# A change to a kernel

A Trainium2 kernel in raw Bass. Each change is traced through the code before it is run; then its result is given, and at the end why.

## The inputs

From the reference program:

~~~python
D_MODEL = 1024
BATCH = 1
SEQ = 256
DEPTH = 2
GRID_W = 64
CTX_LEN = 256
EPS = 1e-6
MIX_WIDTH = D_MODEL
FOURIER_WIDTH = MIX_WIDTH // 4
N_FOURIER_HEADS = 4
FOURIER_HEAD_DIM = FOURIER_WIDTH // N_FOURIER_HEADS
POOL_WIDTH = MIX_WIDTH // 4
POOL_WINDOWS = (2, 4, 8, 16)
POOL_GROUP_DIM = POOL_WIDTH // len(POOL_WINDOWS)
ATTN_WIDTH = MIX_WIDTH // 2
HEAD_DIM = 128
N_Q_HEADS = ATTN_WIDTH // HEAD_DIM
N_KV_HEADS = 2
Q_PER_KV = N_Q_HEADS // N_KV_HEADS
KV_WIDTH = N_KV_HEADS * HEAD_DIM
ROPE_HALF = HEAD_DIM // 2
ROPE_THETA = 10000.0
Q_BLOCK = 128
F_OFF = 0
P_OFF = F_OFF + FOURIER_WIDTH
Q_OFF = P_OFF + POOL_WIDTH
K_OFF = Q_OFF + ATTN_WIDTH
V_OFF = K_OFF + KV_WIDTH
IN_WIDTH = V_OFF + KV_WIDTH
N_EXPERTS = 16
EC_CAPACITY_FACTOR = 2
EXPERT_FF = D_MODEL
CHUNK = 64
D_RWKV = D_MODEL // 2
RWKV_HEAD = 64
RWKV_HEADS = D_RWKV // RWKV_HEAD
LORA_W = 64
LORA_A = 64
LORA_V = 32
LORA_G = 160
RWKV_GN_EPS = 64e-5
D_MLSTM = D_MODEL // 2
MLSTM_HEADS = 4
CONV_W = 4
def setup_inputs(seed=0):
    out = dict(first_inputs(seed))
    for name, value in second_inputs(seed + 1).items():
        if name != "x":
            out[name + "_2"] = value
    return out
def setup_inputs(seed=0):
    import zlib
    import numpy as np
    out = dict(_drawn_inputs(seed))
    spreads = {}
    factors = {'norm1_g': 6.621,
     'norm2_g': 4.078,
     'q_norm_g': 8.0,
     'k_norm_g': 8.0,
     'rw_w_up_2': 3.898,
     'rw_a0_2': 3.094,
     'rw_k_k_2': 197.382,
     'rw_gn_w_2': 58.832,
     'rw_gn_b_2': 129.879,
     'vres_bias_2': 200.0,
     'ml_conv_b_2': 8.0,
     'ml_i_bias_2': 200.0,
     'ml_norm_w_2': 52.93,
     'ffn1_norm_2': 8.0,
     'rw_k_a_2': 3.926,
     'rw_r_k_2': 4.021,
     'vres_down_2': 8.0,
     'vres_up_2': 8.0,
     'ffn2_norm_2': 8.0}
    for name, (base, spread) in spreads.items():
        noise = np.random.default_rng([zlib.crc32(name.encode()), seed]).standard_normal(out[name].shape)
        drawn = base * np.exp(spread * noise) if base else spread * noise
        out[name] = __import__('jax').numpy.asarray(drawn.astype(out[name].dtype))
    for name, factor in factors.items():
        out[name] = (out[name] * factor).astype(out[name].dtype)
    return out
~~~

## The kernel

This version passes the check below. Parts that the changes do not touch are left out, as marked.

~~~python
from contextlib import ExitStack
import numpy as np
import concourse.bass as bass
from concourse import mybir
F32 = mybir.dt.float32
ALU = mybir.AluOpType
ACT = mybir.ActivationFunctionType
AX = mybir.AxisListType
P = 128
D = 1024
KC = D // P
SEQ = 256
# ... lines 13 to 28 left out
TILE = KC * 512
# ... lines 30 to 33 left out
class Signal:
    def __init__(self, nc, ctx, name):
        self.h = ctx.enter_context(nc.semaphore(name))
        self.base = self.count = 0
    def at(self, n):
        return self.base + n
class Steps:
    def __init__(self, eng, order):
        self.eng, self.order = eng, order
    def go(self, ins):
        ins.then_inc(self.order.h, 1)
        self.order.count += 1
    def settle(self):
        if self.order.count > 0:
            self.eng.wait_ge(self.order.h, self.order.count)
    def __call__(self, ins):
        self.go(ins)
        self.settle()
class Core:
    def __init__(self, nc, ctx):
        self.nc = nc
        self.signals = []
        def sig(name):
            s = Signal(nc, ctx, name)
            self.signals.append(s)
            return s
        self.landed = [sig(f"weights_landed_{k}") for k in range(SLOTS + 4)]
        self.used = sig("weights_used")
        self.loaded = sig("small_loads_landed")
        self.stored = sig("output_stored")
        self.pe = sig("matmuls_ready")
        self.pe2 = sig("down_products_ready")
        self.dve = sig("vector_ready")
        self.dve2 = sig("vector_copies_ready")
        self.act = sig("scalar_ready")
        self.act2 = sig("scalar_copies_ready")
        self.pool = sig("tokens_staged")
        self.dve_order = sig("vector_order")
        self.act_order = sig("scalar_order")
        self.fresh = sig("residual_chunk_ready")
        self.scaled = sig("gained_chunk_ready")
        self.squared = sig("chunk_squared")
        self.summed = sig("squares_summed")
        self.mean = sig("mean_square_ready")
        self.turned = sig("mean_square_inverted")
        self.rooted = sig("inverse_rms_ready")
# ... lines 80 to 85 stand in the diff
        self.shifted = sig("chunk_shifted")
        self.delayed = sig("neighbour_scaled")
        self.cleared = sig("shift_buffers_cleared")
        self.convolved = sig("convolution_begun")
        self.tapped = sig("convolution_summed")
        self.silus = sig("convolution_activated")
        self.gated = sig("gate_rows_ready")
        self.logged = sig("gate_rows_logged")
        self.gatecol = sig("gate_columns_turned")
        self.colread = sig("gate_columns_read")
        self.bent = sig("low_rank_inputs_ready")
        self.lowrank = sig("low_rank_products")
        self.lowread = sig("low_rank_read")
        self.vturned = sig("values_turned")
        self.kept = sig("head_output_kept")
        self.scored = sig("head_scores")
        self.decayed = sig("head_decay_ready")
        self.decays = sig("head_decay_exponents")
        self.weighed = sig("head_weights_ready")
        self.headed = sig("head_products")
        self.opened = sig("output_gate_ready")
        self.residual = sig("value_residual_products")
        self.lowered = sig("value_residual_scaled")
        self.valued = sig("values_ready")
        self.normed = sig("heads_normalized")
        self.vrooted = sig("head_deviation_ready")
        self.hturned = sig("heads_turned")
        self.prep = sig("keys_prepared")
        self.prepared = sig("keys_exponents")
        self.headsum = sig("head_sums")
        self.rotated = sig("rotary_products")
        self.rotread = sig("rotary_products_read")
        self.spread = sig("inverse_rms_spread")
        self.beside = sig("branch_b_products")
        self.besideread = sig("branch_b_weighed")
        self.chosen = sig("chosen_tokens_ready")
        self.shared = sig("token_shares_ready")
        self.gathered = sig("tokens_gathered")
        self.staged = sig("expert_inputs_ready")
        self.remained = sig("remaining_tokens_gathered")
        self.remread = sig("remaining_inputs_ready")
        self.given = sig("shares_turned_and_read")
        self.scattered = sig("expert_outputs_scattered")
# ... lines 129 to 132 left out
        self.toksquared = sig("tokens_squared")
# ... lines 134 to 153 left out
    def end(self):
        for s in self.signals:
            s.base = s.count
    def mark(self, ins, s):
        ins.then_inc(s.h, 1)
        s.count += 1
    def load(self, eng, loads, signal=None):
        signal = self.loaded if signal is None else signal
        for place, src in loads:
            eng.dma_start(place, src).then_inc(signal.h, 16)
            signal.count += 16
    def all_loaded(self, eng):
        eng.wait_ge(self.loaded.h, self.loaded.count)
# ... lines 167 to 185 left out
    def issue(self, sp, n):
        width, s = self.tiles[n]
        first = width // 2 if n in self.split else width
        sp.dma_start(self.slot(n)[:, 0:first], s[:, 0:first]).then_inc(self.landed[self.home[n]].h, 16)
        if first < width:
            sp.dma_start(self.slot(n)[:, first:width], s[:, first:width]).then_inc(self.rest.h, 16)
            self.rest.count += 16
# ... lines 193 to 195 left out
    def refill(self, sp, n0, count):
        for n in range(n0, n0 + count):
# ... lines 198 to 209 left out
class Norm:
    def __init__(self, K, X, H, sq, gain, source, eps=EPS):
        self.K, self.X, self.H, self.sq, self.gain, self.source, self.eps = K, X, H, sq, gain, source, eps
        self.fresh, self.given = 0, 0
        self.sum, self.var, self.r = K.tmp[:, 0:SEQ], K.tmp[:, SEQ:2 * SEQ], K.tmp[:, 2 * SEQ:3 * SEQ]
    def refresh(self, v, c):
        K, x = self.K, self.X[:, c, :]
# ... lines 217 to 226 left out
        K = self.K
        v.wait_ge(K.fresh.h, self.fresh_at(c))
        K.mark(v.tensor_scalar(self.H[:, c, :], self.X[:, c, :], self.gain[:, c:c + 1], None, ALU.mult), K.scaled)
    def vector_early(self, v, gains):
        K = self.K
# ... lines 232 to 234 left out
        v.wait_ge(K.fresh.h, K.fresh.count)
# ... lines 236 to 239 left out
        v.wait_ge(K.fresh.h, K.fresh.count)
        self.fresh, self.given = 3, 2 if gains else 0
        if gains:
            v.wait_ge(K.scaled.h, K.scaled.count)
# ... lines 244 to 255 left out
    def scalar_head(self, a_):
        K = self.K
        for c in range(KC):
            a_.wait_ge(K.fresh.h, self.fresh_at(c))
            K.mark(a_.activation(self.sq[:, c, :], self.X[:, c, :], ACT.Square), K.squared)
    def vector_sum(self, v, st, here=True):
        K, sq = self.K, self.sq
# ... lines 263 to 268 left out
        K = self.K
# ... lines 270 to 272 left out
        K = self.K
# ... lines 274 to 277 left out
        K = self.K
# ... lines 279 to 289 left out
def ada_pick(K, pe, rows, bank, at, first, last):
    for j in range(4):
        m = pe.matmul(K.PS[:, bank, at + 2 * j:at + 2 * j + 2], rows[:, j * P:(j + 1) * P], K.pick,
                      start=first and j == 0, stop=last and j == 3, skip_group_check=True)
# ... lines 294 to 296 left out
def heads_project_stage(K, R, H, n, ada, bias, gain, ga, sil, cT, squares, rows, groups, loads, zero, x, sizes, gains, sq, turned, stat, first):
    nc, n0, tiles = K.nc, K.eaten, len(groups)
    n1 = n0 + 4
    one_more = 1 if first else 0
    BANKS, SUMS, ROTATED, SPREAD = 5, 5, 6, (7, 5)
    ADA, PICKED, TOKEN, SCALE = 5, 7, 0, 4
    halves = ((0, 4), (4, 8))
    shift = ada[:, 0:KC, :]
    token = K.tmp[:, 512:520]
    heads = NQ + NKV
    cols = [(h, t) for h in range(heads) for t in range(sizes[h] // P)]
    nc_, nq = len(cols), NQ * sizes[0] // P
    jobs = [job for group in groups for job in group]
    with nc.Block() as block:
        @block.sync
        def _(sp):
            K.refill(sp, n0, tiles + 4)
        place_of, ordinary = [], 0
        for t, group in enumerate(groups):
            for j in range(len(group)):
                ordinary += j < len(group) - 1
                place_of.append((t, j == len(group) - 1, ordinary))
        def made(eng, c):
            t, last, count = place_of[c]
            if last:
                eng.wait_ge(K.used.h, n1 + t + 1)
            else:
                eng.wait_ge(K.pe.h, K.pe.at(count))
        def made_head(eng, h):
            eng.wait_ge(K.dve.h, K.dve.at(h + 1))
        def one(pe, job, c, k, w):
            if job[0] == "f":
                _, col, place, m_ = job
                return pe.matmul(K.PS[:, c % BANKS, 0:m_], w[:, k, col * P:(col + 1) * P], H[:, k, 0:m_], start=k == 0, stop=k == KC - 1)
            _, col, cols, tile, place = job
            return pe.matmul(K.PS[:, c % BANKS, 0:cols], H[:, k, tile * P:(tile + 1) * P], w[:, k, col:col + cols],
                             start=k == 0, stop=k == KC - 1)
        def rotate(pe, h0, count):
            for j in range(count):
                pe.wait_ge(K.scaled.h, K.scaled.at(h0 + j + 1))
                m = pe.matmul(K.PS[:, ROTATED + j // 2, (j % 2) * SEQ:(j % 2 + 1) * SEQ], K.rotT, x[:, h0 + j, 0:SEQ],
                              start=j % 2 == 0, stop=j % 2 == 1, skip_group_check=True)
            K.mark(m, K.rotated)
        @block.tensor
        def _(pe):
            def pick(t, place):
                pe.wait_ge(K.rowread.h, K.rowread.at(place + 1))
# ... lines 344 to 349 stand in the diff
                    m = pe.matmul(K.PS[g:g + 32, SCALE, :], K.ones[:, 0:32], squares[:, k, :], start=k < 4, stop=k >= 4, skip_group_check=True,
                                  tile_position=(0, g))
                K.mark(m, K.summed)
            def sums_turned():
                pe.wait_ge(K.sumread.h, K.sumread.at(1))
                for t in range(4):
                    m = pe.matmul(K.PS[:, TOKEN, t:t + 1], K.tmp[:, t * P:(t + 1) * P], K.ones[:, 0:1], start=t == 0, stop=t == 3,
                                  skip_group_check=True)
                K.mark(m, K.summed)
            def scale_spread():
                pe.wait_ge(K.tokroot.h, K.tokroot.at(1))
                for t in range(4):
                    m = pe.matmul(K.PS[:, SCALE, t * P:(t + 1) * P], token[:, 4 + t:5 + t].broadcast_to([P, P]), K.ident,
                                  start=t == 0, stop=t == 3, skip_group_check=True)
                K.mark(m, K.tokspread)
            def conditioned(t):
                K.arrived(pe, n0 + t)
                K.mark(ada_product(K, pe, sil, n0 + t, ADA + t), K.used)
            squares_summed()
            if first:
                pe.wait_ge(K.act2.h, K.act2.at(1))
            conditioned(0)
            sums_turned()
            conditioned(1)
            pe.wait_ge(K.rowread.h, K.rowread.at(1))
            ada_pick(K, pe, rows[:, 0:512], PICKED, 0, True, False)
            scale_spread()
            K.mark(pick(2, 1), K.picked)
            K.arrived(pe, n0 + 2)
            w = K.slot(n0 + 2).rearrange("p (k f) -> p k f", k=KC)
            for k in range(KC):
                pe.wait_ge(K.even.h, K.even.at(k + 1))
                pe.wait_ge(K.odd.h, K.odd.at(k + 1))
                for c, job in enumerate(groups[0]):
                    if k == 3 and c == 2:
                        K.mark(pick(3, 3), K.picked)
                    m = one(pe, job, c, k, w)
                    if k == KC - 1:
                        if place_of[c][1]:
                            m.then_inc(K.used.h, 3)
                            K.used.count += 3
                        else:
                            K.mark(m, K.pe)
                if k == 1:
                    K.arrived(pe, n0 + 3)
                    K.mark(ada_product(K, pe, sil, n0 + 3, ADA), K.adadone)
                if k == 2:
                    pick(1, 2)
                    K.arrived(pe, n0 + 4)
                    K.mark(ada_product(K, pe, sil, n0 + 4, ADA + 1), K.adadone)
            c = len(groups[0])
            for t in range(1, tiles):
                K.arrived(pe, n1 + t)
                w = K.slot(n1 + t).rearrange("p (k f) -> p k f", k=KC)
                for job in groups[t]:
                    if c >= BANKS:
                        pe.wait_ge(K.dve.h, K.dve.at(c - BANKS + 1))
                    if job[0] == "a":
                        m = ada_product(K, pe, sil, n1 + t, c % BANKS)
                    elif job[0] == "p":
                        pe.wait_ge(K.dve.h, K.dve.at(jobs.index(("a", job[1])) + 1))
                        m = ada_pick(K, pe, job[1], c % BANKS, 0, True, True)
                    else:
                        for k in range(KC):
                            m = one(pe, job, c, k, w)
                    K.mark(m, K.used if place_of[c][1] else K.pe)
                    if c == 8:
                        for i, (h, t_) in enumerate(cols):
                            if t_ == 0:
                                pe.wait_ge(K.squared.h, K.squared.at(h + 1))
                            m = pe.matmul(K.PS[:, SUMS, i:i + 1], sq[:, h, t_ * P:(t_ + 1) * P], K.ones[:, 0:1], start=i == 0,
                                          stop=i == nc_ - 1, skip_group_check=True)
                        K.mark(m, K.mean)
                    if c == 9:
                        rotate(pe, 0, NQ)
                    if c == 11:
                        pe.wait_ge(K.rotread.h, K.rotread.at(1))
                        rotate(pe, NQ, NKV)
                    if c == 13:
                        pe.wait_ge(K.rooted.h, K.rooted.at(1))
                        for j in range(NKV):
                            for t_ in range(4):
                                i = nq + 4 * j + t_
                                m = pe.matmul(K.PS[:, SPREAD[j], t_ * P:(t_ + 1) * P], stat[:, i:i + 1].broadcast_to([P, P]), K.ident,
                                              start=t_ == 0, stop=t_ == 3, skip_group_check=True)
                            K.mark(m, K.spread)
                    c += 1
        @block.scalar
        def _(a_):
# ... lines 439 to 449 stand in the diff
                K.mark(a_.activation(token[:, 4:8], token[:, 0:4], ACT.Sqrt), K.tokroot)
            a_.wait_ge(K.used.h, n0 + 1)
            row(0)
            root()
            a_.wait_ge(K.used.h, n0 + 2)
            row(1)
            for k in range(KC):
                for s, done in enumerate((K.even, K.odd)):
                    here = H[:, k, s * SEQ:(s + 1) * SEQ]
                    a_.wait_ge(K.tokscaled.h, K.tokscaled.at(2 * k + s + 1))
                    K.mark(a_.activation(here, here, ACT.Identity, bias=shift[:, k, s:s + 1]), done)
                if k == 3:
                    for t in range(2):
                        a_.wait_ge(K.adadone.h, K.adadone.at(t + 1))
                        row(2 + t)
            a_.wait_ge(K.dve2.h, K.dve2.at(1 + one_more))
            K.load(a_, loads)
            for h in range(heads):
                made_head(a_, h)
                K.mark(a_.activation(sq[:, h, 0:sizes[h]], x[:, h, 0:sizes[h]], ACT.Square), K.squared)
                K.mark(a_.activation(x[:, h, 0:sizes[h]], x[:, h, 0:sizes[h]], ACT.Copy, scale=gains[h]), K.scaled)
            a_.wait_ge(K.turned.h, K.turned.at(1))
            K.mark(a_.activation(stat[:, 0:nc_], stat[:, 32:32 + nc_], ACT.Sqrt), K.rooted)
        @block.vector
        def _(v):
            st = Steps(v, K.dve_order)
            def rotary(h0, count):
                v.wait_ge(K.scaled.h, K.scaled.at(h0 + count))
                one = turned[:, 0:count, :]
                K.mark(v.tensor_tensor(one, K.PS[:, ROTATED:ROTATED + count // 2, :].rearrange("p b (c t) -> p (b c) t", c=2),
                                       bc(K.sin, 1, count), ALU.mult), K.rotread)
                st(v.tensor_tensor(x[:, h0:h0 + count, 0:SEQ], x[:, h0:h0 + count, 0:SEQ], bc(K.cos, 1, count), ALU.mult))
                v.wait_ge(K.rotread.h, K.rotread.count)
                st(v.tensor_tensor(x[:, h0:h0 + count, 0:SEQ], x[:, h0:h0 + count, 0:SEQ], one, ALU.add))
            if first:
                K.mark(v.memset(sil, 0.0), K.dve2)
                v.wait_ge(K.tokens.h, K.tokens.count)
                K.mark(v.tensor_tensor(squares[:, 0:4, :], R[:, 0:4, :], R[:, 0:4, :], ALU.mult), K.toksquared)
            v.wait_ge(K.summed.h, K.summed.at(1))
            K.mark(v.tensor_copy(K.tmp[:, 0:512], K.PS[:, SCALE, :]), K.sumread)
# ... lines 490 to 495 stand in the diff
                st(v.tensor_tensor(ga[:, a:b, :], columns_of(K, PICKED, 16 + 2 * a, 16 + 2 * b), bc(bias[:, KC + a:KC + b], 2, 2), ALU.add))
                st(v.tensor_scalar(ga[:, a:b, :], ga[:, a:b, :], 1.0, None, ALU.add))
                st(v.tensor_tensor(ga[:, a:b, :], ga[:, a:b, :], bc(gain[:, a:b], 2, 2), ALU.mult))
                if part == 0:
                    v.wait_ge(K.tokspread.h, K.tokspread.at(1))
                for k in range(a, b):
                    for s in range(2):
                        here = slice(s * SEQ, (s + 1) * SEQ)
# ... lines 504 to 509 stand in the diff
                    m = v.tensor_copy(job[2], K.PS[:, c % BANKS, 0:job[3]])
                elif job[0] == "t":
                    m = v.tensor_copy(job[4], K.PS[:, c % BANKS, 0:job[2]])
                elif job[0] == "a":
                    m = v.tensor_copy(job[1], K.PS[:, c % BANKS, :])
                else:
                    m = v.tensor_tensor(job[2], columns_of(K, c % BANKS, 0, 8), bc(job[3], 2, 2), ALU.add)
                K.mark(m, K.dve)
                if c == 9:
                    v.wait_ge(K.mean.h, K.mean.at(1))
                    st(v.tensor_scalar(stat[:, 0:nc_], K.PS[:, SUMS, 0:nc_], 1.0 / HD, EPS, ALU.mult, ALU.add))
                    K.mark(v.reciprocal(stat[:, 32:32 + nc_], stat[:, 0:nc_]), K.turned)
                if c == 11:
                    v.wait_ge(K.rotated.h, K.rotated.at(1))
                    rotary(0, NQ)
                if c == 13:
                    v.wait_ge(K.rotated.h, K.rotated.at(2))
                    rotary(NQ, NKV)
                if c == 15:
                    for j in range(NKV):
                        v.wait_ge(K.spread.h, K.spread.at(j + 1))
                        st(v.tensor_tensor(x[:, NQ + j, :], x[:, NQ + j, :], K.PS[:, SPREAD[j], :], ALU.mult))
                    st(v.tensor_scalar(stat[:, 0:nq], stat[:, 0:nq], float(HD) ** -0.5, None, ALU.mult))
            v.wait_ge(K.dve.h, K.dve.at(len(jobs)))
    K.eaten += tiles + 4
    K.end()
def attention_stage(K, q, k, v_, jobs, prob, probT, stat, rms, mix, sil, rows, NA, sums, fp, pt, W, scr, streams):
    nc, n0 = K.nc, K.eaten
    n = len(jobs)
    PRODUCT, PICKED = 6, 7
    G = scr[:, 0:2 * 512].rearrange("p (i f) -> p i f", i=2)
    Y = scr[:, 1024:1024 + 512].rearrange("p (c t) -> p c t", c=2)
    Dp = scr[:, 1536:1536 + 512].rearrange("p (c t) -> p c t", c=2)
    def pieces(i):
        return range((i - NA) * 8 * streams // (n - NA), (i - NA + 1) * 8 * streams // (n - NA)) if i >= NA else ()
    def scale(i):
        h, qt, k0, kt = jobs[i]
        at = h * (q.shape[2] // P) + qt
        return rms[:, at:at + 1]
    def maxed(i):
        return K.dve.at(3 * i if i else 1)
    def shifted(i):
        return K.dve.at(3 * i + 1 if i else 2)
    def inverted(i):
        return K.dve.at(3 * i + 5 if i + 1 < n else 3 * n)
    with nc.Block() as block:
        @block.tensor
        def _(pe):
            def scores(i):
                h, qt, k0, kt = jobs[i]
                if i >= 2:
                    pe.wait_ge(K.dve.h, inverted(i - 2))
                K.mark(pe.matmul(K.PS[:, i % 2, 0:kt * P], q[:, h, qt * P:(qt + 1) * P],
                                 k[:, h // 2, k0:k0 + kt * P], start=True, stop=True), K.pe)
            def piece(j):
# ... lines 565 to 570 stand in the diff
                    pe.wait_ge(K.mixread.h, K.mixread.at(j - 1))
                if step in (0, 1):
                    for c in range(2):
                        m = pe.matmul(bank[:, c * 256:(c + 1) * 256], fp[:, c, s * SEQ + step * P:s * SEQ + (step + 1) * P],
                                      K.dft_d, start=c == 0, stop=c == 1, skip_group_check=True)
                elif step in (2, 3):
                    for o in range(2):
                        g = 2 * (step - 2) + o
                        for t in range(TT):
                            m = pe.matmul(bank[64 * o:64 * o + 64, 0:SEQ], pt[:, s * TT + t, g * 64:(g + 1) * 64],
                                          W["pool_m"][:, t, g, :], start=t == 0, stop=t == TT - 1, tile_position=(0, 64 * o))
                elif step in (4, 5):
                    c = step - 4
                    for t in range(TT):
                        for part in range(2):
                            m = pe.matmul(bank[:, 0:SEQ], G[:, t, c * 256 + part * P:c * 256 + (part + 1) * P],
                                          W["dft_n"][:, t, part, :], start=t + part == 0, stop=t + part == 2)
                elif step == 6:
                    for c in range(2):
                        m = pe.matmul(bank[:, c * 256:(c + 1) * 256], W["pool"][:, c, :], Dp[:, c, :],
                                      start=c == 0, stop=c == 1, skip_group_check=True)
                else:
                    pe.wait_ge(K.mixread.h, K.mixread.at(8 * s + 6))
                    for o in range(2):
                        for c in range(2):
                            m = pe.matmul(bank[:, o * 256:(o + 1) * 256], W["fourier"][:, c, o * P:(o + 1) * P], Y[:, c, :],
                                          start=o + c == 0, stop=o + c == 2, skip_group_check=True)
                K.mark(m, K.mixed)
            scores(0)
            scores(1)
            for i in range(n):
                h, qt, k0, kt = jobs[i]
                if i < NA:
                    K.arrived(pe, n0 + i)
                    if i >= 1:
                        pe.wait_ge(K.even.h, K.even.at(i))
                    K.mark(ada_product(K, pe, sil, n0 + i, PRODUCT), K.used)
                    if i >= 1:
                        ada_pick(K, pe, rows[:, (i - 1) % 2, :], PICKED, 8 * (i - 1), i == 1, False)
                pe.wait_ge(K.act2.h, K.act2.at(2 * i + 1))
                if i >= 2:
                    pe.wait_ge(K.act2.h, K.act2.at(2 * (i - 2) + 2))
                for j in range(kt):
                    m = pe.transpose(K.PS[:, 2 + i % 2, j * P:(j + 1) * P], prob[:, i % 2, j * P:(j + 1) * P], K.ident)
# ... lines 615 to 617 left out
                pe.wait_ge(K.act2.h, K.act2.at(2 * i + 2))
# ... lines 619 to 683 left out
        def _(a_):
# ... lines 685 to 691 left out
            def normalized(i):
                kt = jobs[i][3]
                a_.wait_ge(K.dve.h, inverted(i))
                K.mark(a_.activation(prob[:, i % 2, 0:kt * P], prob[:, i % 2, 0:kt * P], ACT.Copy,
                                     scale=stat[:, i, 3:4]), K.act2)
            exponents(0)
            normalized(0)
            for i in range(n):
# ... lines 700 to 703 left out
                K.mark(a_.activation(probT[:, i % 2, 0:kt * P], K.PS[:, 2 + i % 2, 0:kt * P], ACT.Copy), K.act2)
                if i + 1 < n:
                    normalized(i + 1)
            a_.wait_ge(K.act2.h, K.act2.at(2 * n))
# ... lines 708 to 722 left out
def choose(K, st, v, M, S, g, codes):
# ... lines 724 to 729 left out
    v.wait_ge(K.chosen.h, K.chosen.count)
# ... lines 731 to 734 left out
def mix_route_stage(K, mix, R, streams, ada, norm2, bias, sil, rows, wr, wr2, M):
    nc, n0, S = K.nc, K.eaten, streams
# ... lines 737 to 739 left out
    ssq = K.tmp[:, 0:8 * nt].rearrange("p (t c) -> p t c", c=KC)
    ms, r, mx, sm = (K.tmp[:, 32 + 4 * i:32 + 4 * i + nt] for i in range(4))
    lg = K.tmp[:, 48:48 + nt * NE].rearrange("p (t e) -> p t e", e=NE)
    low = K.tmp[0:2, 112:112 + NE]
    top = K.tmp[0:S * NE, 160:192].rearrange("p (j m) -> p j m", m=8)
    work, place, code = (K.tmp[0:S * NE, 256 * j:256 * j + 256] for j in (1, 2, 3))
    idle = K.tmp[:, 128:129]
    LG, PR, TURN = K.PS[:, 6, :], K.PS[:, 7, :], 384
    fold, chosen = K.tmp[:, 192:192 + S * NE].rearrange("p (s e) -> p s e", e=NE), K.tmp[:, 256:512]
# ... lines 749 to 752 left out
    with nc.Block() as block:
# ... lines 754 to 757 left out
        def _(pe):
            def side(c):
# ... lines 760 to 763 left out
                if c >= 2:
                    pe.wait_ge(K.act2.h, K.act2.at(c - 1))
                for t in range(nt):
                    m = pe.transpose(K.PS[:, 4 + c % 2, t * P:(t + 1) * P], R[:, c, t * P:(t + 1) * P], K.ident)
                K.mark(m, K.turned)
                if c % together == together - 1:
                    for d in range(c - together + 1, c + 1):
                        for s in range(S):
                            g = 32 * (S * (d % together) + s)
                            m = pe.matmul(LG[g:g + 32, 0:SEQ], wr2[:, s, d, :], R[:, d, s * SEQ:(s + 1) * SEQ], start=d < together,
# ... lines 774 to 826 left out
        def _(a_):
            st = Steps(a_, K.act_order)
            for c in range(KC):
                a_.wait_ge(K.turned.h, K.turned.at(c + 1))
                for t in range(nt):
                    st.go(a_.activation(M.selr[0][:, t * P:(t + 1) * P], K.PS[:, 4 + c % 2, t * P:(t + 1) * P], ACT.Square,
                                        accum_out=ssq[:, index(t), c:c + 1]))
                st.settle()
                if c == KC - 1:
                    a_.sem_inc(K.tokens.h, 1)
                    K.tokens.count += 1
                K.mark(a_.activation(Htm[:, 0:nt, c * P:(c + 1) * P], K.PS[:, 4 + c % 2, 0:nt * P].rearrange("p (t f) -> p t f", f=P),
                                     ACT.Copy), K.act2)
# ... lines 840 to 842 left out
            K.mark(a_.activation(r, ms, ACT.Sqrt), K.first)
            st(a_.activation(idle, idle, ACT.Exp))
            a_.wait_ge(K.dve2.h, K.dve2.at(2))
            K.mark(a_.activation(lg, lg, ACT.Exp), K.first)
# ... lines 847 to 855 left out
        def _(v):
# ... lines 857 to 867 left out
            else:
                both = K.tmp[:, 208:240].rearrange("p (s e) -> p s e", e=NE)
                st(v.tensor_tensor(both, a, b, ALU.add))
                st(v.tensor_tensor(fold[:, 0, :], both[:, 0, :], both[:, 1, :], ALU.add))
            for c in range(KC):
# ... lines 873 to 876 left out
                for s in range(S):
                    x = R[:, c, s * SEQ:(s + 1) * SEQ]
# ... lines 879 to 885 left out
            v.wait_ge(K.tokens.h, K.tokens.at(1))
# ... lines 887 to 889 left out
            v.wait_ge(K.first.h, K.first.at(1))
# ... lines 891 to 898 left out
            v.wait_ge(K.first.h, K.first.at(2))
# ... lines 900 to 923 left out
def moe_stage(K, M, R, ga, shift, gate, streams, layer, loads, squares):
    n0, S = K.eaten, streams
    hs, hT = M.hs, M.hT
    TURNED, GIVEN = 2, 6
    def first(e):
        return n0 + (4 + 6 * (e - 1) if e else 0)
    def down(e):
        return n0 + 6 * NE - 2 if e == NE - 1 else first(e + 1) + 4
# ... lines 932 to 944 left out
    with K.nc.Block() as block:
        @block.sync
        def _(sp):
            K.refill(sp, n0, 6 * NE // 2)
            if loads:
                sp.wait_ge(K.chosen.h, K.chosen.at(2))
                K.load(sp, loads)
            K.refill(sp, n0 + 6 * NE // 2, 6 * NE // 2)
        @block.tensor
        def _(pe):
            def gate_up(e, kh, hf):
                n = first(e) + 2 * kh + hf
# ... lines 957 to 964 left out
            def turn_hidden(e):
                pe.wait_ge(K.dve.h, K.dve.at(2 * e + 2))
                if e >= 1:
                    pe.wait_ge(K.act2.h, K.act2.at((1 + S) * (e - 1) + 1))
# ... lines 969 to 972 left out
            def down_up(e):
                n = down(e)
                pe.wait_ge(K.act2.h, K.act2.at((1 + S) * e + 1))
# ... lines 976 to 989 left out
            for e in range(NE + 1):
# ... lines 991 to 1026 left out
                for g, p, bank in scatters(e):
                    if p == 0:
                        pe.wait_ge(K.given.h, K.given.at(min(g + 2, 4)))
                        pe.wait_ge(K.act2.h, K.act2.at((1 + S) * (4 * g + 4)))
# ... lines 1031 to 1042 left out
        def _(a_):
            def act_down(e):
                a_.wait_ge(K.pe2.h, K.pe2.at(e + 1))
                K.mark(a_.activation(hT[:, :, 0:S * CAP], K.PS[:, TURNED, :].rearrange("p (k s) -> p k s", k=KC)[:, :, 0:S * CAP], ACT.Copy),
                       K.act2)
            def act_hidden(e):
                for hf in range(2):
                    a_.wait_ge(K.used.h, first(e) + 2 + hf + 1)
                    K.mark(a_.activation(hs[64:64 + S * CAP, hf, :], K.PS[0:S * CAP, hf, :], ACT.Silu), K.act)
            def act_out(e):
                a_.wait_ge(K.used.h, down(e) + 2)
                for s in range(S):
                    K.mark(a_.activation(M.Y[e // 4 % 2][32 * (e % 4):32 * (e % 4) + 32, s, 0:512], K.PS[32 * s:32 * s + 32, 3, :], ACT.Copy),
                           K.act2)
# ... lines 1057 to 1067 left out
            if squares is not None:
                for p in range(4 * S):
                    s, c0 = p // 4, 2 * (p % 4)
                    a_.wait_ge(K.added.h, K.added.at(2 * (12 * S + p + 1)))
                    K.mark(a_.activation(squares[:, c0:c0 + 2, s * SEQ:(s + 1) * SEQ], R[:, c0:c0 + 2, s * SEQ:(s + 1) * SEQ], ACT.Square), K.toksquared)
                a_.wait_ge(K.toksquared.h, K.toksquared.at(4 * S))
            a_.wait_ge(K.act2.h, K.act2.at((1 + S) * NE))
        @block.vector
        def _(v):
# ... lines 1077 to 1092 left out
            for e in range(NE + 1):
# ... lines 1094 to 1100 left out
                for g, p, bank in scatters(e):
# ... lines 1102 to 1106 left out
                    for h in range(2):
                        x = R[:, c0 + h, s * SEQ:(s + 1) * SEQ]
# ... lines 1109 to 1122 left out
    at, out = 0, {}
# ... lines 1124 to 1127 left out
CONST1, N_CONST1 = columns([("ident", P), ("ones", P), ("rotT", P), ("pick", 2), ("dft_d", 256), ("cos", SEQ), ("sin", SEQ),
# ... lines 1129 to 1132 left out
def block1(K, T, second_block, layers=DEPTH):
    nc, A = K.nc, K.work
    R = K.R.rearrange("p (k t) -> p k t", k=KC)
# ... lines 1136 to 1139 left out
    K.ga2 = ga2
    for layer in range(layers):
# ... lines 1142 to 1160 left out
        squares = A[:, 0:4096].rearrange("p (k t) -> p k t", k=KC)
# ... lines 1162 to 1174 left out
        heads_project_stage(K, R, H, 2 * SEQ, ada, vc("ada_b"), vc("norm1"), ga1, sil,
                            K.tmp[:, 0:16].rearrange("p (k s) -> p k s", k=KC), squares, A[:, 6144:8192], groups, loads, W["pool"],
# ... lines 1177 to 1195 left out
        M.aff, M.codes, M.r = K.small[:, 256:320], K.small[:, 320:384], K.tmp[:, 36:40]
        mix_route_stage(K, mix, R, streams, ada, vc("norm2"), vc("ada_b"), sil, A[:, 10752:11776].rearrange("p (i f) -> p i f", i=2), wr,
                        scr[:, 0:512].rearrange("p (s k e) -> p s k e", s=2, k=KC), M)
        moe_stage(K, M, R, ga2, ada[:, 24:32, :], ada[:, 40:48, :], streams, layer, second_block if last else [], None if last else squares)
# ... lines 1200 to 1208 left out
def ffn_stage(K, N, scr, headed, following, gains, loads=()):
# ... lines 1210 to 1216 left out
    with nc.Block() as block:
# ... lines 1218 to 1242 left out
        def add(pe, j, b, n, wait, first=False, last=False):
            wait(n)
            w = K.slot(n).rearrange("p (c f) -> p c f", c=4)[:, 0:2, :]
            for c in range(2):
                pe.wait_ge(K.dve.h, K.dve.at(0) + 2 * j + c + 1)
                for o in range(KC):
                    m = pe.matmul(K.PS[:, o // 2, (o % 2) * SEQ:(o % 2 + 1) * SEQ], w[:, c, o * P:(o + 1) * P], hid[:, b, c, :],
                                  start=first and c == 0 and o % 2 == 0, stop=last and c == 1 and o % 2 == 1,
# ... lines 1251 to 1255 left out
        def _(pe):
# ... lines 1257 to 1260 left out
            add(pe, 0, 0, n0 + 2, plain, first=True)
# ... lines 1262 to 1272 left out
        def _(sp):
# ... lines 1274 to 1277 left out
            K.load(sp, loads)
# ... lines 1279 to 1342 left out
    K.pe.count += 2 * STEPS
    K.pe2.count += STEPS
    K.act.count += 2 * STEPS
    K.dve.count += 2 * STEPS
    K.dve2.count += 2 * STEPS
    K.linear.count += 2 * STEPS
    K.eaten += 2 * STEPS
    K.used.count += 2 * STEPS
# ... lines 1351 to 1354 left out
def mixer_stage(K, N, Z, QK, loads, A, vc, causal, VF, layer):
# ... lines 1356 to 1359 left out
    spare = (K.tmp[:, 3 * SEQ:4 * SEQ], K.sil, Z[:, ZC - 1, :])
# ... lines 1361 to 1364 left out
    one, f, n, lf, F_, g, _, em = (A.rows[rows, k * SEQ:(k + 1) * SEQ] for k in range(8))
# ... lines 1366 to 1376 left out
    with nc.Block() as block:
        @block.sync
        def _(sp):
            K.load(sp, loads)
# ... lines 1381 to 1735 left out
def out_stage(K, mix, N):
    nc, n0, R = K.nc, K.eaten, N.X
    with nc.Block() as block:
# ... lines 1739 to 1752 left out
        def _(v):
            for c in range(KC):
# ... lines 1755 to 1758 left out
                K.mark(v.tensor_tensor(R[:, c, :], K.PS[:, c, 0:SEQ], R[:, c, :], ALU.add), K.fresh)
# ... lines 1760 to 1816 left out
def rwkv_inverse_stage(K, E, Q, R, Kt, Bt, V, LT, MT, RK, RB, Vt, Ktt, Btt, Qtt, X, XT, Pr, off, levels, eye, MV, U, XQ):
# ... lines 1818 to 1821 left out
    with K.nc.Block() as block:
        @block.tensor
        def _(pe):
# ... lines 1825 to 1862 left out
            form(3, Bt, R)
# ... lines 1864 to 1869 left out
            form(2, Kt, R)
# ... lines 1871 to 1893 left out
            pe.wait_ge(K.act2.h, K.act2.at(1))
# ... lines 1895 to 1946 left out
        def _(a_):
# ... lines 1948 to 1950 left out
            for b in range(1, LEVELS):
# ... lines 1952 to 1954 left out
                if b == 1:
                    a_.wait_ge(K.pe2.h, K.pe2.at(1))
                    K.mark(a_.activation(MV, K.PS[:, 6:8, :], ACT.Copy), K.act2)
# ... lines 1958 to 1960 left out
def recurrence_stage(K, XQ, R, RK, RB, Vt, Ktt, Btt, U, SA, S, Y, wend, sq, gn_w, gn_b, BON, G, YA, YB, H, r, gates, late, out):
# ... lines 1962 to 1971 left out
    with nc.Block() as block:
# ... lines 1973 to 1976 left out
        def _(pe):
# ... lines 1978 to 2005 left out
            for c in range(NCH):
                i, o = c // 2, half(c)
                if c > 0:
                    for n, (bank, a) in enumerate(((0, XQ), (3, R))):
# ... lines 2010 to 2159 left out
def block2(K, T, layers=DEPTH):
    nc, m = K.nc, K.main
    chunks = "p (c t) -> p c t"
    X = m[:, 4096:6144].rearrange(chunks, c=KC)
# ... lines 2164 to 2177 left out
        at, w = VEC2[name]
        return vec[:, at:at + w]
    K.strict, K.incl, K.heads64 = K.const("strict", CONST2), K.const("incl", CONST2), K.const("heads64", CONST2)
    K.ident, K.ones = K.const("ident", CONST2), K.const("ones", CONST2)
# ... lines 2182 to 2186 left out
    ahead = norm("ffn1", K.R.rearrange("p (k t) -> p k t", k=KC)[:, :, 0:SEQ])
    for layer in range(layers):
        K.ffn_src = (T["f1_in"][layer], T["f1_out"][layer])
# ... lines 2190 to 2226 left out
        S = Z[:, 12, :].rearrange("p (a v) -> p a v", a=4)
# ... lines 2228 to 2232 left out
        K.ffn_src = (T["f2_in"][layer], T["f2_out"][layer])
# ... lines 2234 to 2237 left out
def host_layout2(np, I, T, fm, col_tiles, ffn_tiles, row_tiles):
# ... lines 2239 to 2248 left out
    first = [(0, 1536), (1536, 1664), (1664, 1792), (1792, 1824)]
    T["mix_in"] = col_tiles(cols(w, first + [(ml, ml + 4), 28, (ml + 4, ml + 8), 60, (rw, ml), (ml + 8, ml + 8 + 2048), P]))
    mu = fm(cols(mu, first + [96]))
# ... lines 2252 to 2263 left out
        T[n] = c(I[n + "_2"])
    T["br_a"], T["br_b"] = col_tiles(I["br_a_2"], D)[:, 0], col_tiles(I["br_b_2"], D)[:, 0]
    T["mix_out"] = col_tiles(I["w_out_2"])
def build_tiles(K, T, layers1=DEPTH, layers2=DEPTH):
# ... lines 2268 to 2288 left out
        K.tiles += ffn(T["f2_in"], T["f2_out"])
WORK = 16896
INS = ["xT", "ctxT", "cT", "consts1", "consts2", "vec1", "dft_n", "pool_m", "w_fourier", "w_pool", "w_router", "ada_w", "w_in", "w_out",
       "gate_up", "down", "vec2", "f1_in", "f1_out", "mix_in", "rw_w_up", "rw_a_up", "rw_g_up", "vres_down", "vres_up",
       "br_a", "br_b", "mix_out", "f2_in", "f2_out"]
def program(nc, *args, layers1=DEPTH, layers2=DEPTH):
    T = dict(zip(INS, args[:-1]))
    out = args[-1]
    with ExitStack() as ctx:
        K = Core(nc, ctx)
        def sb(name, width):
            return ctx.enter_context(nc.sbuf_tensor(name, [P, width], F32))
        ring = sb("weight_ring", SLOTS * TILE)
        main = sb("main", 4096 + 4096 + WORK)
        K.R = main[:, 0:4096]
        K.H = main[:, 4096:8192]
        K.work = main[:, 8192:8192 + WORK]
        K.HW = main[:, 4096:4096 + 8192]
        K.main = main[:, :]
        shared = sb("constants", N_CONST2 + 3840)
        consts, spare = shared[:, 0:N_CONST2], N_CONST2 + 3840 - TILE
        assert N_CONST1 <= spare
        K.vec = sb("vectors", max(DEPTH * N_VEC1, N_VEC2))[:, :]
        K.small = sb("small", 384)[:, :]
        K.tmp = sb("tmp", 1024)[:, :]
        K.sil = sb("conditioning", 256)[:, :]
        K.aux = shared[:, N_CONST2:N_CONST2 + 3840]
        K.places = [ring[:, TILE * s:TILE * (s + 1)] for s in range(SLOTS)] + [shared[:, spare:spare + TILE], K.work[:, MIX:MIX + TILE], K.H, K.work[:, ROOM:ROOM + TILE]]
        K.PS = ctx.enter_context(nc.psum_tensor("banks", [P, 8, 512], F32))[:, :, :]
        def const(name, table=CONST1):
            at, w = table[name]
            return consts[:, at:at + w]
        K.ident, K.ones, K.rotT, K.pick, K.dft_d = (const(n) for n in ("ident", "ones", "rotT", "pick", "dft_d"))
        K.cos, K.sin, K.iota = const("cos"), const("sin"), const("iota")
        K.const = const
        build_tiles(K, T, layers1, layers2)
        block = layers1 * TILES1
        def allowed(n):
            more = [SPARE] if n < block else []
            return list(range(SLOTS)) + more + ([MIXED, ONCE, ROOMY] if n < block and n % TILES1 >= ROUTED else [])
        K.place_tiles(allowed, {0: [SPARE], **{TILES1 * layer + ROUTED - 3: [ONCE] + [ROOMY] * (layer == DEPTH - 1) for layer in range(layers1)},
                                  **{TILES1 * layer + ROUTED - 2: [MIXED] for layer in range(layers1)}},
                      {TILES1 * (layer + 1): [MIXED] for layer in range(layers1)})
        K.out = out
# ... lines 2333 to 2343 stand in the diff
        block2(K, T, layers2)
def host_constants(np):
    f = np.float64
    c = {"ident": np.eye(P), "ones": np.ones((P, P)), "heads64": np.kron(np.eye(2), np.ones((64, 64)))}
    rot = np.zeros((P, P))
    for half in (0, 64):
        for i in range(32):
            rot[half + i, half + 32 + i] = -1.0
            rot[half + 32 + i, half + i] = 1.0
    c["rotT"] = rot.T
    c["pick"] = (np.arange(P)[:, None] % 32 == np.arange(2)[None, :])
    n = np.arange(64)
    ang = 2 * np.pi * np.outer(n, n) / 64
    c["dft_d"] = np.concatenate([np.kron(np.eye(2), np.cos(ang) / 8), np.kron(np.eye(2), -np.sin(ang) / 8)], 1)
    t = np.arange(SEQ)
    inv = (np.float32(10000.0) ** (-np.arange(0, 64, 2, dtype=np.float32) / np.float32(64))).astype(np.float32)
    row = np.outer(inv, (t // 64).astype(np.float32)).astype(np.float32)
    col = np.outer(inv, (t % 64).astype(np.float32)).astype(np.float32)
    a = np.concatenate([row, row, col, col], 0).astype(f)
    c["cos"], c["sin"] = np.cos(a), np.sin(a)
    tok = np.arange(SEQ).reshape(TT, P).T
    c["iota"] = np.tile(np.arange(1, CAP + 1), (P, 1))
    s = np.arange(P) % CH
    tt = np.arange(CH)
    c["strict"] = s[:, None] < tt[None, :]
    c["incl"] = s[:, None] <= tt[None, :]
    lvT = []
    for b in range(6):
        w = 1 << b
        mT = (s[:, None] // (2 * w) == tt[None, :] // (2 * w)) & (s[:, None] // w % 2 == 0) & (tt[None, :] // w % 2 == 1)
        lvT.append(mT)
    c["levelsT"] = np.concatenate(lvT, 1)
    c["eye2"] = s[:, None] == tt[None, :]
    c["causal"] = (tok[:, :, None] <= t[None, None, :]).reshape(P, -1)
    c["keep"] = np.tile(t % CH != 0, (P, 1))
    consts = [np.concatenate([c[name].astype(np.float32) for name in table], 1) for table in (CONST1, CONST2)]
    ang = 2 * np.pi * (np.outer(t, t) % SEQ) / SEQ
    dn = np.stack([np.cos(ang) / 16, np.sin(ang) / 16]).reshape(2, TT, P, SEQ).transpose(2, 1, 0, 3)
    pm = np.zeros((4, SEQ, SEQ))
    for g, win in enumerate((2, 4, 8, 16)):
        lo, hi = np.clip(t - win // 2, 0, SEQ), np.clip(t + win // 2, 0, SEQ)
        inside = (t[:, None] >= lo[None, :]) & (t[:, None] < hi[None, :])
        pm[g] = inside / (hi - lo)[None, :] - np.eye(SEQ)
    pm = pm.reshape(4, TT, P, SEQ).transpose(2, 1, 0, 3)
    return consts, np.ascontiguousarray(dn.astype(np.float32)), np.ascontiguousarray(pm.astype(np.float32))
def host_layout(np, I):
# ... lines 2390 to 2398 left out
        L, k, _ = w.shape
# ... lines 2400 to 2404 left out
    T = {}
    T["xT"] = c(I["x"][0].reshape(SEQ, KC, P).transpose(2, 1, 0))
    T["ctxT"] = c(I["ctx"][0].reshape(SEQ, KC, P).transpose(2, 1, 0))
    T["cT"] = c(np.stack([fm(I["c"][0]), fm(I["c_ctx"])], -1)).reshape(P, 2 * KC)
    (T["consts1"], T["consts2"]), T["dft_n"], T["pool_m"] = host_constants(np)
# ... lines 2410 to 2413 left out
        T[name] = col_tiles(I[name])
# ... lines 2415 to 2434 left out
~~~

## The check

Each version is built for the chip and then run in the instruction-level simulator with its race detector on. The run must end, and the outputs must be finite and agree with the reference within bounds. A version can fail by a data race, a semaphore race, a deadlock, NaN or inf, wrong values, a read of memory that it has not written, or a refusal by the build. The simulator fills memory that was never written with NaN and refuses most reads of bytes that still belong to an earlier tile. The race detector takes semaphore waits and drains, with what follows from them, as order. Queue order serves between TensorE's matmuls and transposes, except in the row-tile case below; on another engine it does not order a compute instruction's write after an earlier compute instruction's read, whatever the distance. It also counts as data races, when nothing orders them, two engines on one PSUM bank and 32-partition quadrant, reads included; two matmuls from different row tiles of one tiling mode into one bank and quadrant; and two Pool instructions in which different Q7 cores both read or both write the same 16 partitions, the cores being counted from each operand's start partition. A wait on an engine's compute instruction covers its earlier compute instructions. Most reads of SBUF or PSUM bytes last written under another tensor's name are refused, padding included.

## Change 1, to the kernel above

~~~diff
--- before.py
+++ after.py
@@ -80,6 +80,7 @@
         self.linear = sig("gate_scaled")
         self.first = sig("conditioning_landed")
         self.tokens = sig("tokens_landed")
+        self.tables = sig("rotary_and_fourier_tables_landed")
         self.even = sig("tokens_modulated")
         self.odd = sig("context_modulated")
         self.read = sig("chunk_read_out")
@@ -344,6 +345,7 @@
                 return ada_pick(K, pe, rows[:, place * 512:(place + 1) * 512], PICKED, 8 * t, False, place == 3)
             def squares_summed():
                 if first:
+                    pe.wait_ge(K.first.h, K.first.count)
                     pe.wait_ge(K.toksquared.h, K.toksquared.at(2))
                 for k in range(KC):
                     g = 32 * (k % 4)
@@ -439,11 +441,11 @@
             def row(place):
                 K.mark(a_.activation(rows[:, place * 512:(place + 1) * 512], K.PS[:, ADA + place % 2, :], ACT.Copy), K.rowread)
             if first:
+                a_.wait_ge(K.tokens.h, K.tokens.count)
+                K.mark(a_.activation(squares[:, 4:8, :], R[:, 4:8, :], ACT.Square), K.toksquared)
                 a_.wait_ge(K.first.h, K.first.count)
                 a_.wait_ge(K.dve2.h, K.dve2.at(1))
                 K.mark(a_.activation(sil[:, :, 0:2], cT, ACT.Silu), K.act2)
-                a_.wait_ge(K.tokens.h, K.tokens.count)
-                K.mark(a_.activation(squares[:, 4:8, :], R[:, 4:8, :], ACT.Square), K.toksquared)
             a_.activation(K.tmp[:, 1023:1024], K.ones[:, 0:1], ACT.Sqrt)
             def root():
                 a_.wait_ge(K.tokinv.h, K.tokinv.at(1))
@@ -485,11 +487,15 @@
                 K.mark(v.memset(sil, 0.0), K.dve2)
                 v.wait_ge(K.tokens.h, K.tokens.count)
                 K.mark(v.tensor_tensor(squares[:, 0:4, :], R[:, 0:4, :], R[:, 0:4, :], ALU.mult), K.toksquared)
+            if first:
+                v.wait_ge(K.act2.h, K.act2.at(1))
             v.wait_ge(K.summed.h, K.summed.at(1))
             K.mark(v.tensor_copy(K.tmp[:, 0:512], K.PS[:, SCALE, :]), K.sumread)
             v.wait_ge(K.summed.h, K.summed.at(2))
             st(v.tensor_scalar(token[:, 0:4], K.PS[:, TOKEN, 0:4], 1.0 / (32 * D), EPS, ALU.mult, ALU.add))
             K.mark(v.reciprocal(token[:, 0:4], token[:, 0:4]), K.tokinv)
+            if first:
+                v.wait_ge(K.first.h, K.first.count)
             for part, (a, b) in enumerate(halves):
                 v.wait_ge(K.picked.h, K.picked.at(part + 1))
                 st.go(v.tensor_tensor(ada[:, a:b, :], columns_of(K, PICKED, 2 * a, 2 * b), bc(bias[:, a:b], 2, 2), ALU.add))
@@ -504,6 +510,8 @@
                         K.mark(v.scalar_tensor_tensor(out=H[:, k, here], in0=R[:, k, here], scalar=ga[:, k, s:s + 1], in1=K.PS[:, SCALE, here],
                                                       op0=ALU.mult, op1=ALU.mult), K.tokscaled)
             K.mark(v.memset(zero, 0.0), K.dve2)
+            if first:
+                v.wait_ge(K.tables.h, K.tables.count)
             for c, job in enumerate(jobs):
                 made(v, c)
                 if job[0] == "f":
@@ -565,6 +573,7 @@
                 s, step, bank = j // 8, j % 8, K.PS[:, 6 + j % 2, :]
                 if j == 0:
                     K.all_loaded(pe)
+                    pe.wait_ge(K.tables.h, K.tables.count)
                 if j < 2:
                     pe.wait_ge(K.turned.h, K.turned.at(1))
                 else:
@@ -2333,11 +2342,13 @@
         with nc.Block() as block:
             @block.sync
             def _(sp):
-                K.load(sp, [(K.tmp[:, 0:16], T["cT"]), (consts[:, 0:N_CONST1], T["consts1"]),
+                R = K.R.rearrange("p (k t) -> p k t", k=KC)
+                soon, _ = CONST1["dft_d"]
+                K.load(sp, [(R[:, :, 0:SEQ], T["xT"]), (R[:, :, SEQ:], T["ctxT"])], K.tokens)
+                K.load(sp, [(K.tmp[:, 0:16], T["cT"]), (consts[:, 0:soon], T["consts1"][:, 0:soon]),
                             (K.vec[:, 0:DEPTH * N_VEC1].rearrange("p (l c) -> p l c", l=DEPTH), T["vec1"].rearrange("l p c -> p l c"))], K.first)
-                R = K.R.rearrange("p (k t) -> p k t", k=KC)
-                K.load(sp, [(R[:, :, 0:SEQ], T["xT"]), (R[:, :, SEQ:], T["ctxT"])], K.tokens)
                 K.follow(sp, -1)
+                K.load(sp, [(consts[:, soon:N_CONST1], T["consts1"][:, soon:N_CONST1])], K.tables)
         K.end()
         keep, _ = CONST2["keep"]
         block1(K, T, [(consts[:, 2 * P:keep], T["consts2"][:, 2 * P:keep]), (K.vec[:, 0:N_VEC2], T["vec2"][0])], layers1)
~~~

### Trace

1. The diff, in order:
 - `Core` gains one semaphore, `K.tables`.
 - `squares_summed` on TensorE gains `pe.wait_ge(K.first.h, K.first.count)` when `first`.
 - On ScalarE the Square of `R[:, 4:8, :]` moves ahead of the `K.first` wait and the Silu of `cT`.
 - On VectorE three waits appear when `first`: `act2.at(1)` before the copy into `K.tmp[:, 0:512]`, `K.first` before the `halves` loop, and `K.tables` before the jobs loop.
 - The attention stage's `piece(0)` gains a TensorE wait on `K.tables`.
 - The opening sync block loads the tokens first, then `cT`, the head of `consts1` and `vec`, then `follow`, then the tail of `consts1` on `K.tables`.

2. Split point. `CONST1` lists ident 128, ones 128, rotT 128, pick 2, then dft_d 256, cos, sin and the rest. `const` unpacks `at, w = table[name]`, so `soon, _ = CONST1["dft_d"]` gives soon = 386. The head load writes columns 0 to 385 and the tail writes 386 to `N_CONST1`. Source and destination slices match in shape, and together they cover every column once. Both are DMAs from DRAM into SBUF, and sliced columns of `consts2` are loaded in the same form elsewhere.

3. Semaphore values. `K.tokens` receives two loads, 32. `K.first` receives `cT`, the head and `vec`, 48. `K.tables` receives one, 16. Each wait is for the full total. The Trainium skill states that only the full count of a DMA semaphore means the data landed, and that partial counts mix engines. With totals of 32, 48 and 16, no subset of completions can satisfy a wait. `K.end()` moves `base`, but these waits use `.count`, which is absolute, so 16 stays right in attention on both layers. In `mix_route_stage`, `K.first.at(1)` is 49 and `K.tokens.at(1)` is 33 on layer 0, as before.

4. Does TensorE read `K.ones` before it lands? Previously ScalarE waited on `K.first` before its Square, so `toksquared.at(2)` brought that order along. Now the Square precedes the wait. The added `pe.wait_ge(K.first.h, K.first.count)` stands ahead of the first matmul with `K.ones[:, 0:32]`, which replaces the lost order. `K.ident`, `K.pick` and `K.rotT`, read later on TensorE, all lie below column 386 and follow the same wait.

5. ScalarE after the swap: wait tokens 32, Square into `squares[:, 4:8, :]`, wait first 48, wait `dve2.at(1)`, Silu of `cT` into `sil[:, :, 0:2]`, then the Sqrt that reads `K.ones[:, 0:1]`. The Square reads only R, which both token DMAs have filled at 32. The Sqrt read stays behind the `K.first` wait. `toksquared` gets one increment from ScalarE and one from VectorE; TensorE waits for 2, which needs both.

6. Does VectorE overwrite `cT` while the Silu still reads it? `cT` is `K.tmp[:, 0:16]`, and `v.tensor_copy(K.tmp[:, 0:512], K.PS[:, SCALE, :])` covers it. Before, the Silu preceded the Square on ScalarE, so the wait on `summed` covered it. With the swap, `summed.at(1)` no longer follows the Silu. The new `v.wait_ge(K.act2.h, K.act2.at(1))` stands directly before, and `act2` is incremented by the Silu itself. The write after read is closed.

7. Can that wait lock up? The Silu needs tokens 32, first 48 and `dve2` at 1. VectorE issues `v.memset(sil, 0.0)`, which marks `dve2`, before any of its own waits in this block. TensorE needs first and both squares, neither of which waits on TensorE. VectorE's second input, `summed`, then comes from TensorE. No cycle appears. TensorE's own `act2.at(1)` before `conditioned(0)` is met by the same Silu.

8. VectorE reads of `vec`: `bias` and `gain` enter in the `halves` loop, part 0 being chunks 0 to 3. The explicit `K.first` wait of 48 precedes it. `gains[h]` on ScalarE and later reads follow ScalarE's own wait.

9. Readers of the tail. cos and sin are read by VectorE in `rotary`, first called at c = 11. The wait for 16 stands before c = 0, so c = 11 and 13 are covered. dft_d is read by TensorE in `piece` steps 0 and 1, for j = 0, 1, 8, 9. The wait sits under `j == 0`, on the same queue ahead of all of them. iota and any further columns are used in later stages; those readers are left out. VectorE has passed `K.tables` in layer 0's projection and TensorE in its attention before routing starts.

10. Could the tail DMA never be issued? It comes after `K.follow(sp, -1)`, whose body is left out. That call already ended this opening block, before any consumer of weights is built, and with -1 it names the initial tiles. Nothing printed makes it depend on `K.tables`. VectorE waits for the tail only after TensorE has had its first weight tiles, so a slow ring delays the table but holds nothing in a loop.

11. Could the tail collide with a weight tile or the later constants? The spare place starts at `spare`, and `assert N_CONST1 <= spare` keeps the ranges apart. The `consts2` load over `consts[:, 2 * P:keep]` waits on `chosen.at(2)` in the last layer's MoE stage, long after VectorE and TensorE observed 16. No write after write is open.

12. Names and space: the inner `R` is now assigned before its first use in `_`. One semaphore is added against the 256 on the core, of which some are reserved; the listing declares on the order of a hundred. No buffer grows.

13. Weighing: the riskiest access is the copy over `cT` in `K.tmp[:, 0:512]`, closed by VectorE's wait on `act2.at(1)`. The next is TensorE's read of `K.ones`, closed by its `K.first` wait. The only residue is an unprinted reader of the tail. The forecast is a pass.

Verdict before the run: it passes the check (chance of passing: 90 in 100).

### Result

The version passed the check.

## Why change 1 passed

A near version failed with a data race:

~~~text
RaceCondition: Single-core race (core 0)
WRITE(tmp) without proper synchronization with prior op READ(tmp) which is Activation instruction #2, but this WRITE is only synchronized with Activation instructions through #1.
Prior Instruction I-461 : ACT Activation wait:S[vector_copies_ready]>=1 out=[dt.float32@conditioning_set:[[256, 128], [32, 8], [1, 2]]] in=[dt.float32@tmp_set:[[1024, 128], [1, 16]], 0, 1, 0] func=ActivationFunctionType.Silu  update:S[scalar_copies_ready]++1
Current Instruction I-540 : DVE TensorCopy wait:S[squares_summed]>=1 out=[dt.float32@tmp_set:[[1024, 128], [1, 512]]] in=[dt.float32@banks_set+2048:[[4096, 128], [1, 512]]]  update:S[token_squares_read]++1
~~~

From that version to this one:

~~~diff
--- before.py
+++ after.py
@@ -488,4 +488,6 @@
                 v.wait_ge(K.tokens.h, K.tokens.count)
                 K.mark(v.tensor_tensor(squares[:, 0:4, :], R[:, 0:4, :], R[:, 0:4, :], ALU.mult), K.toksquared)
+            if first:
+                v.wait_ge(K.act2.h, K.act2.at(1))
             v.wait_ge(K.summed.h, K.summed.at(1))
             K.mark(v.tensor_copy(K.tmp[:, 0:512], K.PS[:, SCALE, :]), K.sumread)
~~~

The swap on ScalarE was the easiest place to break. `cT` is `K.tmp[:, 0:16]`, and the Silu into `sil[:, :, 0:2]` reads it. VectorE later overwrites those columns with `K.mark(v.tensor_copy(K.tmp[:, 0:512], K.PS[:, SCALE, :]), K.sumread)`.

Before the change the Silu stood ahead of the Square. VectorE's wait on `summed` implied `toksquared.at(2)`, hence the Square, and so the earlier Silu as well. The check states that a wait on an engine's compute instruction covers its earlier compute instructions. With the Square first, that chain ends before the Silu.

The near version shows the gap. The Silu, I-461, is Activation instruction #2, and I-540 "is only synchronized with Activation instructions through #1", the Square. I-540 waited only on `squares_summed`.

The lines that differ are `if first:` and `v.wait_ge(K.act2.h, K.act2.at(1))`. The Silu itself increments `K.act2`, which is `scalar_copies_ready` in the message, so the copy now follows the read.

Another order lost by the swap is TensorE's read of `K.ones`. `pe.wait_ge(K.first.h, K.first.count)` restores it before the first sum.

The trace in hindsight. The forecast was right. Step 6 decided it: it named the write over `cT`, explained why `summed` no longer covers the Silu, and closed it with the wait on `act2`. The near version's message reports exactly that pair. Step 4 rightly closed the read of `K.ones`.



Step 9 left the readers of iota open, step 10 rested on the unprinted body of `K.follow`, and step 11 relied on `chosen`, whose increments are left out. The pass settles these doubts for the simulator's check; a run on a chip is not run.

To carry over. When two instructions on one engine are swapped, list every other engine that relied on a wait for the later one to cover the earlier one, and check that each is still ordered, by a wait or an explicit drain or what follows from them, before it overwrites what the moved instruction reads.
